# A change to a kernel

A Trainium2 kernel in Tile for eight cores. Each change is traced through the code before it is run; then its result is given, and at the end why.

## The inputs

From the reference program:

~~~python
D_MODEL = 1024
BATCH = 1
SEQ = 512
DEPTH = 2
EXPAND = 2
BRANCH = EXPAND * D_MODEL
N_HEADS = 16
QK_HALF = 64
V_DIM = 2 * QK_HALF
QK_WIDTH = N_HEADS * 2 * QK_HALF
N_MIXERS = 2
CHUNK = 128
SGU_GROUPS = 16
SGU_GROUP_DIM = BRANCH // SGU_GROUPS
N_BUCKETS = 32
MAX_DISTANCE = 128
Q_BLOCK = 128
EPS = 1e-6
N_ATTN = (DEPTH + 1) // 2
N_SGU = DEPTH // 2
kernel_name = "hybrid_diffattn_chunked_sgu"
_drawn_inputs = setup_float32
def setup_float32(seed: int = 0) -> dict:
    key = jax.random.key(0)
    ks = jax.random.split(key, 17)
    f32 = jnp.float32
    n = lambda k, shape, s: jax.random.normal(k, shape, f32) * s
    return {
        "x": n(ks[0], (BATCH, SEQ, D_MODEL), 1.0),
        "rel_bias": n(ks[1], (N_BUCKETS, N_HEADS), 0.5),
        "attn_norm": 1.0 + n(ks[2], (N_ATTN, D_MODEL), 0.02),
        "attn_w_in": n(ks[3], (N_ATTN, D_MODEL, 2 * QK_WIDTH + 2 * BRANCH), D_MODEL ** -0.5),
        "attn_lam_q1": n(ks[4], (N_ATTN, QK_HALF), 0.1),
        "attn_lam_k1": n(ks[5], (N_ATTN, QK_HALF), 0.1),
        "attn_lam_q2": n(ks[6], (N_ATTN, QK_HALF), 0.1),
        "attn_lam_k2": n(ks[7], (N_ATTN, QK_HALF), 0.1),
        "attn_subln": 1.0 + n(ks[8], (N_ATTN, V_DIM), 0.02),
        "attn_w_out": n(ks[9], (N_ATTN, BRANCH, D_MODEL), BRANCH ** -0.5),
        "sgu_norm": 1.0 + n(ks[10], (N_SGU, D_MODEL), 0.02),
        "sgu_w_in": n(ks[11], (N_SGU, D_MODEL, 3 * BRANCH), D_MODEL ** -0.5),
        "sgu_v_norm": 1.0 + n(ks[12], (N_SGU, BRANCH), 0.02),
        "sgu_w_s": n(ks[13], (N_SGU, SGU_GROUPS, CHUNK, CHUNK), CHUNK ** -0.5),
        "sgu_b_s": 1.0 + n(ks[14], (N_SGU, SGU_GROUPS, CHUNK), 0.02),
        "sgu_w_out": n(ks[15], (N_SGU, BRANCH, D_MODEL), BRANCH ** -0.5),
        "final_norm": 1.0 + n(ks[16], (D_MODEL,), 0.02),
    }
def setup_float32(seed=0):
    import zlib
    import numpy as np
    out = dict(_drawn_inputs(seed))
    spreads = {}
    factors = {'attn_lam_k1': 3.421,
     'attn_lam_q2': 3.625,
     'attn_subln': 5.257,
     'sgu_norm': 3.438,
     'sgu_v_norm': 8.0,
     'sgu_b_s': 6.214,
     'final_norm': 2.856}
    for name, (base, spread) in spreads.items():
        noise = np.random.default_rng([zlib.crc32(name.encode()), seed]).standard_normal(out[name].shape)
        drawn = base * np.exp(spread * noise) if base else spread * noise
        out[name] = __import__('jax').numpy.asarray(drawn.astype(out[name].dtype))
    for name, factor in factors.items():
        out[name] = (out[name] * factor).astype(out[name].dtype)
    return out
def setup_inputs():
    return {k: jnp.asarray(v).astype(jnp.bfloat16) for k, v in setup_float32(0).items()}
~~~

## The kernel

This version passes the check below.

~~~python
import math
import numpy as np
import concourse.bass as bass
from concourse import mybir
AF = mybir.ActivationFunctionType
OP = mybir.AluOpType
AX = mybir.AxisListType
BF = mybir.dt.bfloat16
F32 = mybir.dt.float32
CORE = ("core_a", "core_b", "hbm")
ALL = [list(range(8))]
EPS = 1e-6
def input_shard_spec():
    return {
        "rel_bias": (None, CORE),
        "sgu_v_norm": (None, CORE),
        "sgu_w_s": (None, CORE, None, None),
        "sgu_b_s": (None, CORE, None),
    }
def _bucket(n):
    if n < 16:
        return n
    big = 16 + int(np.float32(np.log(np.float32(n) / np.float32(16))) / np.float32(math.log(8.0)) * np.float32(16))
    return min(big, 31)
def kernel(tc, ins, outs):
    nc = tc.nc
    V, S, G, T, SP = nc.vector, nc.scalar, nc.gpsimd, nc.tensor, nc.sync
    import ml_dtypes
    cst = np.zeros((128, 384), np.float32)
    cst[:, 0:128] = np.eye(128)
    cst[:, 128:256] = np.eye(128)[::-1]
    cst[:, 256:384] = np.triu(np.ones((128, 128)))
    oh = np.zeros((33, 640), np.float32)
    for j in range(640):
        n = 511 - j
        if n >= 0:
            oh[_bucket(n), j] = 1.0
        else:
            oh[32, j] = 1.0
    cst_d = nc.inline_tensor(cst.astype(ml_dtypes.bfloat16), name="cst_tab")
    oh_d = nc.inline_tensor(oh.astype(ml_dtypes.bfloat16), name="oh_tab")
    rb_d = nc.dram_tensor("rb_scratch", [2, 640], BF)
    I32 = mybir.dt.int32
    lam_init = 0.8 - 0.6 * math.exp(0.0)
    with tc.sbuf_pool(name="sb", bufs=1) as sb, tc.sbuf_pool(name="wk", bufs=3) as wk, \
         tc.psum_pool(name="ps", bufs=8) as psp:
        def t(name, shape, dt=BF):
            return sb.tile(shape, dt, name=name)
        def ps(name, shape, dt=F32, tag="P"):
            return psp.tile(shape, dt, name=name, tag=tag, bufs={"P": 3, "S": 3, "O": 2}[tag])
        yA = [t(f"yA{h}", [128, 8, 64]) for h in range(2)]
        hA = [t(f"hA{i}", [128, 4, 8, 64]) for i in range(2)]
        vss = t("vss", [128, 8, 4], F32)
        R2 = t("R2", [128, 8, 64])
        zA = [t(f"zA{h}", [128, 8, 64]) for h in range(2)]
        fin_all = t("fin_all", [64, 8, 1024])
        shared = [*yA, *hA, R2, vss, *zA, fin_all]
        with tc.collective(replica_groups=ALL, shared_outs=[s[:] for s in shared], sems=9) as cc, \
                tc.manual_schedule():
            sem = iter(cc.sems)
            def a2a(dst, src):
                s = next(sem)
                inc = cc.remote_dma_broadcast_einops(dst[:], src, remote_sem=s, rearrange="R p (S f) -> S p R f")
                cc.wait_inc(s, inc, acquire=[dst[:]])
            def ag(dst, src, pat="R p f -> S p R f"):
                s = next(sem)
                inc = cc.remote_dma_broadcast_einops(dst[:], src, remote_sem=s, repeat=pat)
                cc.wait_inc(s, inc, acquire=[dst[:]])
            def after(d, other):
                tc.add_manual_dep(d.ins, other.ins.name, mybir.DependencyInfo(
                    mybir.DependencyClass.Sync, mybir.DependencyReason.DATA), reason="keep the link free")
            xs = t("xs", [128, 4, 1024])
            C = t("C", [128, 384])
            ident, Jm, triT = C[:, 0:128], C[:, 128:256], C[:, 256:384]
            ohs = t("ohs", [33, 640])
            tab = t("tab", [33, 2])
            grow = t("grow", [27, 128])
            lv = t("lv", [1, 4, 64])
            warmt = t("warmt", [128, 128])
            jkt = t("jkt", [128, 1024])
            dex = t("dex", [128, 1], F32)
            dsq = t("dsq", [128, 1], F32)
            V.memset(warmt[:], 0.0)
            V.memset(tab[32:33, :], -1e30)
            SP.dma_start(out=C[:], in_=cst_d[:])
            for i in range(3):
                (SP if i == 1 else S).dma_start(out=xs[:, i, :], in_=ins["x"][0, i * 128:(i + 1) * 128, :])
            S.activation(dex[:], warmt[:, 0:1], AF.Tanh)
            SP.dma_start(out=ohs[:], in_=oh_d[:])
            SP.dma_start(out=tab[0:32, :], in_=ins["rel_bias"][:, :])
            pid = SP.partition_id()
            G.dma_start(out=grow[0:8, :], in_=ins["attn_norm"][0].rearrange("(k p) -> k p", p=128))
            for i, nm_ in enumerate(["attn_lam_q1", "attn_lam_q2", "attn_lam_k1", "attn_lam_k2"]):
                G.dma_start(out=lv[:, i, :], in_=ins[nm_][:, :])
            ones = t("ones", [128, 128])
            G.memset(ones[:], 1.0)
            onef = t("onef", [128, 128], F32)
            G.memset(onef[:], 1.0)
            epst = t("epst", [128, 1], F32)
            G.memset(epst[:], EPS)
            exps = t("exps", [128, 4, 4], F32)
            for i, e in enumerate((-0.5, 0.5, -1.0, -2.0)):
                G.memset(exps[:, i, :], e)
            ptmp = t("ptmp", [128, 4], F32)
            def gpow(out, in_, add, e):
                p, n = in_.shape[0], in_.shape[1]
                if add is not None:
                    G.tensor_scalar(ptmp[0:p, 0:n], in_, add, None, OP.add)
                    in_ = ptmp[0:p, 0:n]
                G.tensor_tensor(out, in_, exps[0:p, (-0.5, 0.5, -1.0, -2.0).index(e), 0:n], OP.pow)
            wi = ins["attn_w_in"][0].rearrange("(k p) (s c) -> p k s c", p=128, c=256)
            w = sb.tile([128, 4, 8, 256], BF, name="w", tag="w")
            def load_w(s, a, b):
                return SP.dma_start(out=w[:, s, a:b, :], in_=wi[:, a:b, bass.ds(pid + 8 * s, 1), :])
            wl = [load_w(0, 0, 4), load_w(0, 4, 8)]
            SP.dma_start(out=xs[:, 3, :], in_=ins["x"][0, 384:512, :])
            for s_ in range(1, 4):
                for a_ in (0, 4):
                    wl.append(load_w(s_, a_, a_ + 4))
                    if s_ > 1 or a_:
                        after(wl[-1], wl[-3])
            def warm(n):
                wt_ = ps("warm", [128, 128])
                for _ in range(n):
                    T.matmul(wt_[:], warmt[:], warmt[:], start=True, stop=True)
            warm(24)
            rsb = t("rsb", [2, 640])
            gc = t("gc", [128, 27], F32)
            Gp = t("Gp", [128, 2, 512])
            Gb = t("Gb", [128, 2, 512])
            hT = t("hT", [128, 8, 512])
            ss = t("ss", [128, 4], F32)
            rs = t("rs", [128, 4], F32)
            dR = t("dR", [128, 4, 128], F32)
            hG = t("hG", [128, 8, 512])
            def load_block(i):
                for hf in range(2):
                    tp = ps("tp", [128, 4, 128], BF, tag="PS"[hf])
                    for k in range(4):
                        T.transpose(tp[:, k, :], xs[:, i, (hf * 4 + k) * 128:(hf * 4 + k + 1) * 128], ident)
                    dst = hT[:, hf * 4:hf * 4 + 4, i * 128:(i + 1) * 128]
                    if hf == 0:
                        V.tensor_copy(dst, tp[:])
                    else:
                        S.activation(dst, tp[:], AF.Copy)
            def gfold(r):
                for k in range(8):
                    V.tensor_scalar(hG[:, k, r:r + 256], hT[:, k, r:r + 256], gc[:, k:k + 1], None, OP.mult)
            grs = {}
            def gram(i):
                grs[i] = ps("gr", [128, 128], tag="O")
                for k in range(8):
                    blk_ = hT[:, k, i * 128:(i + 1) * 128]
                    T.matmul(grs[i][:], blk_, blk_, start=(k == 0), stop=(k == 7))
            def ssum(i):
                V.scalar_tensor_tensor(jkt[:, 0:128], grs[i][:], 1.0 / 1024, ident, OP.mult, OP.mult,
                                       accum_out=ss[:, i:i + 1])
            def rstd(a, b):
                gpow(rs[:, a:b], ss[:, a:b], EPS, -0.5)
                for i in range(a, b):
                    V.tensor_scalar(dR[:, i, :], ident, rs[:, i:i + 1], None, OP.mult)
            load_block(0)
            gps = ps("gps", [128, 8], BF, tag="O")
            T.transpose(gps[:], grow[0:8, :], ident[0:8, 0:8])
            V.tensor_copy(gc[:, 0:8], gps[:])
            load_block(1)
            gfold(0)
            for a, b in ((0, 512), (512, 640)):
                rp = ps("rp", [2, 512], tag="O")
                T.matmul(rp[:, 0:b - a], tab[:, :], ohs[:, a:b], start=True, stop=True)
                S.activation(rsb[:, a:b], rp[:, 0:b - a], AF.Copy)
            rv = rsb[:]
            for h in range(2):
                src = rsb[h:h + 1, :]
                S.dma_start(out=Gp[:, h, :], in_=bass.AP(src.tensor, src.offset, [list(src.ap[0]), [1, 128], [1, 512]]))
            load_block(2)
            qT = [t(f"qT{h}", [128, 512]) for h in range(2)]
            kT = [t(f"kT{h}", [128, 512]) for h in range(2)]
            vs = t("vs", [128, 4, 256])
            sg = t("sg", [128, 4, 256])
            R = t("R", [128, 512], F32)
            pq = [ps("pj", [128, 512]) for h in range(2)]
            def qproj(r, kh):
                for h in range(2):
                    for k in range(kh * 4, kh * 4 + 4):
                        T.matmul(pq[h][:, r:r + 256], w[:, 0, k, h * 128:(h + 1) * 128], hG[:, k, r:r + 256],
                                 start=(k == 0), stop=(k == 7))
            def kproj(h):
                pj = ps("pj", [128, 512])
                for k in range(8):
                    T.matmul(pj[:], w[:, 1, k, h * 128:(h + 1) * 128], hG[:, k, :], start=(k == 0), stop=(k == 7))
                return pj
            def qe(h):
                V.scalar_tensor_tensor(qT[h][:], pq[h][:], 0.125, R[:], OP.mult, OP.mult)
            def ke(h, pj):
                V.tensor_tensor(kT[h][:], pj[:], R[:], OP.mult)
            def proj_v(b):
                pj = ps("pjv", [128, 256])
                for k in range(8):
                    T.matmul(pj[:], hG[:, k, b * 128:(b + 1) * 128], w[:, 2, k, :], start=(k == 0), stop=(k == 7))
                S.activation(vs[:, b, :], pj[:], AF.Copy, scale=rs[:, b:b + 1])
            def gate(b):
                pj = ps("pjg", [128, 256])
                for k in range(8):
                    T.matmul(pj[:], hG[:, k, b * 128:(b + 1) * 128], w[:, 3, k, :], start=(k == 0), stop=(k == 7))
                th = wk.tile([128, 256], F32, name="th", bufs=2)
                S.activation(th[:], pj[:], AF.Tanh, scale=hrs[:, b:b + 1])
                V.scalar_tensor_tensor(sg[:, b, :], th[:], 1.0, pj[:], OP.add, OP.mult)
            nm = t("nm", [128, 2, 4, 2], F32)
            ll = t("ll", [128, 2, 4, 2], F32)
            rl = t("rl", [128, 2, 4], F32)
            Ps, dgs, pts, aTs, ops = {}, {}, {}, {}, {}
            def SM(h, i):
                n = (i + 1) * 128
                P = wk.tile([128, 2, 512], BF, name="P", bufs=4)
                Ps[h, i] = P
                sps_ = []
                for f in range(2):
                    sp = ps("sp", [128, 512], tag="S")
                    lo, hi = 64 * f, 64 * f + 64
                    T.matmul(sp[:, 0:n], qT[h][lo:hi, i * 128:(i + 1) * 128], kT[h][lo:hi, 0:n], start=True, stop=True)
                    sps_.append(sp)
                for f in range(2):
                    sS = wk.tile([128, 512], F32, name="sS", bufs=4)
                    V.tensor_tensor_reduce(sS[:, 0:n], sps_[f][:, 0:n], Gb[:, h, 512 - n:512], -1.0, 3e38, OP.add, OP.min,
                                           nm[:, h, i, f:f + 1])
                    S.activation(P[:, f, 0:n], sS[:, 0:n], AF.Exp, scale=-1.0, bias=nm[:, h, i, f:f + 1],
                                 accum_out=ll[:, h, i, f:f + 1])
            def CF(h, i, eng):
                l1, l2 = ll[:, h, i, 0:1], ll[:, h, i, 1:2]
                dg = wk.tile([128, 128], BF, name="dg", bufs=4)
                V.reciprocal(rl[:, h, i:i + 1], l2)
                V.tensor_scalar(B1[:, h, i:i + 1], l1, l1, ems[:, i:i + 1], OP.mult, OP.mult)
                eng.tensor_scalar(dg[:], idn[:], rl[:, h, i:i + 1], l1, OP.mult, OP.mult)
                dgs[h, i] = dg
            def PT(h, i, eng):
                n = (i + 1) * 128
                P, dg = Ps[h, i], dgs[h, i]
                pt = ps("pt", [128, 512])
                for j in range(i + 1):
                    T.matmul(pt[:, j * 128:(j + 1) * 128], P[:, 0, j * 128:(j + 1) * 128], ident, start=True, stop=False)
                    T.matmul(pt[:, j * 128:(j + 1) * 128], P[:, 1, j * 128:(j + 1) * 128], dg[:], start=False, stop=True)
                aT = wk.tile([128, 512], BF, name="aT", bufs=4)
                if eng is S:
                    S.activation(aT[:, 0:n], pt[:, 0:n], AF.Copy)
                else:
                    V.tensor_copy(aT[:, 0:n], pt[:, 0:n])
                aTs[h, i] = aT
            def AV(h, i):
                o = ps("o", [128, 128], tag="O")
                ops[h, i] = o
                for j in range(i + 1):
                    T.matmul(o[:], aTs[h, i][:, j * 128:(j + 1) * 128], vs[:, j, h * 128:(h + 1) * 128],
                             start=(j == 0), stop=(j == i))
                S.activation(jkt[:, 0:128], o[:], AF.Square, scale=sms[:, i:i + 1], accum_out=oss[:, h, i:i + 1])
                gpow(orr[:, h, i:i + 1], oss[:, h, i:i + 1], B1[:, h, i:i + 1], -0.5)
            oss = t("oss", [128, 2, 4], F32)
            orr = t("orr", [128, 2, 4], F32)
            B1 = t("B1", [128, 2, 4], F32)
            yT = [t(f"yT{h}", [128, 512]) for h in range(2)]
            ys = {}
            def Y(h, i):
                y = wk.tile([128, 128], BF, name="y", bufs=4)
                V.scalar_tensor_tensor(y[:], ops[h, i][:], orr[:, h, i:i + 1],
                                       sg[:, i, h * 128:(h + 1) * 128], OP.mult, OP.mult)
                ys[h, i] = y
            def YT(h, i, eng):
                yp = ps("yp", [128, 128], BF)
                T.transpose(yp[:], ys[h, i][:], ident)
                if eng is S:
                    S.activation(yT[h][:, i * 128:(i + 1) * 128], yp[:], AF.Copy, scale=gsub[:])
                else:
                    V.tensor_scalar(yT[h][:, i * 128:(i + 1) * 128], yp[:], gsub[:], None, OP.mult)
            qproj(0, 0)
            gram(0)
            gram(1)
            ssum(0)
            load_block(3)
            ssum(1)
            gfold(256)
            qproj(0, 1)
            gram(2)
            ssum(2)
            rstd(0, 3)
            qproj(256, 0)
            gram(3)
            ssum(3)
            rstd(3, 4)
            Rp = ps("Rp", [128, 512], tag="S")
            Rq = ps("Rq", [128, 128], tag="S")
            for i in range(3):
                T.matmul(Rp[:, i * 128:(i + 1) * 128], onef[:], dR[:, i, :], start=True, stop=True)
            S.activation(R[:, 0:384], Rp[:, 0:384], AF.Copy)
            qproj(256, 1)
            T.matmul(Rq[:], onef[:], dR[:, 3, :], start=True, stop=True)
            S.activation(R[:, 384:512], Rq[:], AF.Copy)
            for a, b, nm_ in ((8, 16, "sgu_norm"), (25, 27, "sgu_v_norm")):
                SP.dma_start(out=grow[a:b, :], in_=ins[nm_][0].rearrange("(k p) -> k p", p=128))
            SP.dma_start(out=grow[16:24, :], in_=ins["final_norm"].rearrange("(k p) -> k p", p=128))
            SP.dma_start(out=grow[24:25, :], in_=ins["attn_subln"][:, :])
            lp = t("lp", [1, 2, 64], F32)
            V.tensor_tensor(lp[:], lv[:, 0:2, :], lv[:, 2:4, :], OP.mult)
            ls = t("ls", [1, 2], F32)
            V.tensor_reduce(ls[:], lp[:], AX.X, OP.add)
            le = t("le", [1, 2], F32)
            S.activation(le[:], ls[:], AF.Exp)
            nl1 = t("nl1", [1, 1], F32)
            G.tensor_tensor(nl1[:], le[:, 1:2], le[:, 0:1], OP.subtract)
            G.tensor_scalar(nl1[:], nl1[:], -lam_init, None, OP.add)
            hrs = t("hrs", [128, 4], F32)
            G.tensor_scalar(hrs[:], rs[:], 0.5, None, OP.mult)
            ms = t("ms", [128, 4], F32)
            G.tensor_scalar(ms[:], ss[:], EPS, 1.0 / 128, OP.add, OP.mult)
            ems = t("ems", [128, 4], F32)
            G.tensor_scalar(ems[:], ms[:], 128 * EPS, None, OP.mult)
            sms = t("sms", [128, 4], F32)
            gpow(sms[:], ms[:], None, 0.5)
            qe(0)
            pk0 = kproj(0)
            qe(1)
            ke(0, pk0)
            gf = ps("gf", [128, 512], tag="S")
            T.matmul(gf[:], Jm, Gp[:, 0, :], start=True, stop=True)
            S.activation(Gb[:, 0, :], gf[:], AF.Copy)
            proj_v(0)
            SM(0, 3)
            nlp = ps("nlp", [128, 1], tag="O")
            T.matmul(nlp[:], onef[0:1, :], nl1[:], start=True, stop=True)
            nlam = t("nlam", [128, 1], F32)
            V.tensor_copy(nlam[:], nlp[:])
            idn = t("idn", [128, 128], F32)
            V.tensor_scalar(idn[:], ident, nlam[:], None, OP.mult)
            pk1 = kproj(1)
            SM(0, 2)
            ke(1, pk1)
            CF(0, 3, G)
            gp2 = ps("gps2", [128, 27], BF, tag="O")
            T.transpose(gp2[:], grow[:], ident[0:27, 0:27])
            V.tensor_copy(gc[:, 8:27], gp2[:, 8:27])
            gsub = t("gsub", [128, 1], F32)
            G.tensor_scalar(gsub[:], gc[:, 24:25], 0.5 * (1.0 - lam_init), None, OP.mult)
            proj_v(1)
            SM(0, 1)
            CF(0, 2, G)
            gf = ps("gf", [128, 512], tag="P")
            T.matmul(gf[:], Jm, Gp[:, 1, :], start=True, stop=True)
            S.activation(Gb[:, 1, :], gf[:], AF.Copy)
            proj_v(2)
            SM(0, 0)
            CF(0, 1, G)
            proj_v(3)
            SM(1, 3)
            CF(0, 0, G)
            PT(0, 3, S)
            gate(3)
            SM(1, 2)
            CF(1, 3, G)
            PT(0, 2, S)
            AV(0, 3)
            gate(2)
            SM(1, 1)
            CF(1, 2, G)
            PT(0, 1, S)
            AV(0, 2)
            Y(0, 3)
            gate(1)
            SM(1, 0)
            CF(1, 1, V)
            PT(0, 0, S)
            AV(0, 1)
            Y(0, 2)
            gate(0)
            CF(1, 0, V)
            PT(1, 3, S)
            AV(0, 0)
            Y(0, 1)
            YT(0, 3, V)
            PT(1, 2, V)
            AV(1, 3)
            Y(0, 0)
            YT(0, 2, S)
            YT(0, 1, V)
            PT(1, 1, V)
            AV(1, 2)
            Y(1, 3)
            YT(0, 0, S)
            a2a(yA[0], yT[0][:])
            PT(1, 0, V)
            AV(1, 1)
            Y(1, 2)
            YT(1, 3, S)
            AV(1, 0)
            Y(1, 1)
            YT(1, 2, V)
            Y(1, 0)
            YT(1, 1, S)
            YT(1, 0, V)
            a2a(yA[1], yT[1][:])
            xm = t("xm", [64, 1024])
            SP.dma_start(out=xm[:], in_=ins["x"][0].rearrange("(r p) d -> p r d", p=64)[:, bass.ds(pid, 1), :])
            woh = [t(f"wo{h}", [128, 8, 1024]) for h in range(2)]
            wod = ins["attn_w_out"][0].rearrange("(r h p) d -> p r h d", p=128, h=2)
            bulk = []
            def blk(out, in_, gate_on=None):
                d = SP.dma_start(out=out, in_=in_)
                if len(bulk) >= 2:
                    after(d, bulk[-2])
                if gate_on is not None:
                    after(d, gate_on)
                bulk.append(d)
            for h in range(2):
                for q in range(4):
                    blk(woh[h][:, q * 2:q * 2 + 2, :], wod[:, q * 2:q * 2 + 2, h, :])
            wsr = t("wsr", [128, 2, 128])
            SP.dma_start(out=wsr[:], in_=ins["sgu_w_s"][0].rearrange("g t s -> t g s"))
            bsr = t("bsr", [1, 256])
            SP.dma_start(out=bsr[:], in_=ins["sgu_b_s"][:, :, :].rearrange("o g t -> o (g t)"))
            si = ins["sgu_w_in"][0].rearrange("(k p) (s c) -> p k s c", p=128, c=256)
            w2 = t("w2", [128, 3, 8, 256])
            for s in (1, 2, 0):
                blk(w2[:, s, :, :], si[:, :, bass.ds(pid + 8 * s, 1), :])
            wph = [t("wp0", [128, 8, 1024]), sb.tile([128, 8, 1024], BF, name="wp1", tag="w")]
            wpd = ins["sgu_w_out"][0].rearrange("(r h p) d -> p r h d", p=128, h=2)
            for q in range(2):
                blk(wph[0][:, q * 2:q * 2 + 2, :], wpd[:, q * 2:q * 2 + 2, 0, :])
            def outproj(wt, act, h, evac):
                for hf in range(2):
                    acc = ps("acc", [128, 256])
                    for o in range(4):
                        oc = hf * 4 + o
                        for r in range(8):
                            T.matmul(acc[:, o * 64:(o + 1) * 64], wt[h][:, r, oc * 128:(oc + 1) * 128], act[:, r, :],
                                     start=(r == 0), stop=(r == 7))
                    evac(hf, acc)
            xT = t("xT", [128, 512])
            xp = ps("xp", [128, 512], BF)
            for k in range(8):
                T.transpose(xp[:, k * 64:(k + 1) * 64], xm[:, k * 128:(k + 1) * 128], ident[0:64, 0:64])
            S.activation(xT[:], xp[:], AF.Copy)
            Gs = t("Gs", [128, 8, 64])
            Gf = t("Gf", [128, 8, 64])
            gv = t("gv", [128, 2], F32)
            x1p = t("x1p", [128, 512], F32)
            x1 = t("x1", [128, 512], F32)
            def half(x, hf):
                return x[:, hf * 256:hf * 256 + 256]
            def ev0(hf, acc):
                V.tensor_tensor(half(x1p, hf), acc[:], half(xT, hf), OP.add)
            outproj(woh, yA[0], 0, ev0)
            V.tensor_scalar(gv[:], gc[:, 25:27], 0.5, None, OP.mult)
            V.tensor_copy(Gs[:], gc[:, 8:16].unsqueeze(2).broadcast_to([128, 8, 64]))
            V.tensor_copy(Gf[:], gc[:, 16:24].unsqueeze(2).broadcast_to([128, 8, 64]))
            Gsf, Gff = Gs[:].rearrange("p k f -> p (k f)"), Gf[:].rearrange("p k f -> p (k f)")
            sq = t("sq", [128, 512])
            xg = t("xg", [128, 512], F32)
            S.activation(dsq[:], onef[:, 0:1], AF.Sqrt)
            h2 = t("h2", [128, 8, 64])
            h2f = h2[:].rearrange("p k f -> p (k f)")
            def ev1(hf, acc):
                V.tensor_tensor(half(x1, hf), acc[:], half(x1p, hf), OP.add)
                S.activation(half(sq, hf), half(x1, hf), AF.Square)
                V.tensor_tensor(half(h2f, hf), half(x1, hf), half(Gsf, hf), OP.mult)
                ag(hA[hf], h2[:, hf * 4:hf * 4 + 4, :], "R p k f -> S p k R f")
            outproj(woh, yA[1], 1, ev1)
            sps = ps("sps", [128, 64], tag="O")
            for k in range(8):
                T.matmul(sps[:], ones[:], sq[:, k * 64:(k + 1) * 64], start=(k == 0), stop=(k == 7))
            r1f = t("r1f", [128, 64], F32)
            S.activation(r1f[:], sps[:], AF.Sqrt, scale=1.0 / 1024, bias=epst[:])
            r1g = t("r1g", [128, 64])
            with nc.allow_low_precision("row scale of a bf16 operand"):
                V.reciprocal(r1g[:], r1f[:])
            ag(R2, r1g[:])
            S.activation(dex[:], r1f[:, 0:1], AF.Tanh)
            R2f = R2[:].rearrange("p r f -> p (r f)")
            def hsl(k, r0, r1):
                return hA[k // 4][:, k % 4, r0:r1, :].rearrange("p r f -> p (r f)")
            wT = t("wT", [128, 2, 128])
            wtp = ps("wtp", [128, 2, 128], BF)
            for g in range(2):
                T.transpose(wtp[:, g, :], wsr[:, g, :], ident)
            V.tensor_tensor(wT[:], wtp[:], triT.unsqueeze(1).broadcast_to([128, 2, 128]), OP.mult)
            bp = ps("bp", [128, 256])
            T.matmul(bp[:], ones[0:1, :], bsr[:], start=True, stop=True)
            bB = t("bB", [128, 256])
            S.activation(bB[:], bp[:], AF.Copy, scale=0.5)
            warm(20)
            vr = t("vr", [128, 4, 256])
            vsum = t("vsum", [128, 4], F32)
            vps = [ps("vp", [128, 256], tag="PPPS"[b]) for b in range(4)]
            arrived = None
            for k0 in (0, 4):
                for b in range(4):
                    for k in range(k0, k0 + 4):
                        mm = T.matmul(vps[b][:], hsl(k, 2 * b, 2 * b + 2), w2[:, 1, k, :], start=(k == 0), stop=(k == 7))
                        if k0 == 4 and arrived is None:
                            arrived = mm
            hN = hT
            for i in range(2):
                V.tensor_tensor(hN[:, 4 * i:4 * i + 2, :], hA[i][:, 0:2, :, :].rearrange("p k r f -> p k (r f)"),
                                R2f.unsqueeze(1).broadcast_to([128, 2, 512]), OP.mult)
                V.tensor_tensor(hN[:, 4 * i + 2:4 * i + 4, :], hA[i][:, 2:4, :, :].rearrange("p k r f -> p k (r f)"),
                                R2f.unsqueeze(1).broadcast_to([128, 2, 512]), OP.mult)
            for b in range(4):
                V.tensor_copy(vr[:, b, :], vps[b][:])
                S.activation(jkt[:, 0:256], vps[b][:], AF.Square, accum_out=vsum[:, b:b + 1])
            ag(vss, vsum[:])
            for q in range(2, 6):
                blk(wph[q // 4][:, q % 4 * 2:q % 4 * 2 + 2, :], wpd[:, q % 4 * 2:q % 4 * 2 + 2, q // 4, :], arrived if q == 2 else None)
            for q in range(6, 8):
                blk(wph[q // 4][:, q % 4 * 2:q % 4 * 2 + 2, :], wpd[:, q % 4 * 2:q % 4 * 2 + 2, q // 4, :])
            rsn = ps("rsn", [128, 4], tag="O")
            for b in range(4):
                T.matmul(rsn[:, b:b + 1], R2f[0:1, b * 128:(b + 1) * 128], ones[0:1, 0:1], start=True, stop=True)
            e2 = t("e2", [128, 4], F32)
            S.activation(e2[:], rsn[:], AF.Copy)
            gpow(e2[:], e2[:], None, -2.0)
            G.tensor_scalar(e2[:], e2[:], EPS, None, OP.mult)
            zT = [t(f"zT{g}", [128, 512]) for g in range(2)]
            def gate2(g):
                gp = ps("gp", [128, 512])
                for k in range(8):
                    T.matmul(gp[:], w2[:, 2, k, g * 128:(g + 1) * 128], hN[:, k, :], start=(k == 0), stop=(k == 7))
                th = wk.tile([128, 512], F32, name="th2", tag="sS", bufs=4)
                S.activation(th[:], gp[:], AF.Tanh, scale=0.5)
                m = wk.tile([128, 512], BF, name="mm", bufs=2)
                V.scalar_tensor_tensor(m[:], th[:], 1.0, gp[:], OP.add, OP.mult)
                return m
            def u_(g, evac):
                for hf in range(2):
                    up = ps("up", [128, 256])
                    for k in range(8):
                        T.matmul(up[:], w2[:, 0, k, g * 128:(g + 1) * 128], hN[:, k, hf * 256:hf * 256 + 256],
                                 start=(k == 0), stop=(k == 7))
                    evac(hf, up)
            def mix(g):
                yp = ps("yps", [128, 4, 128])
                for b in range(4):
                    T.matmul(yp[:, b, :], vr[:, b, g * 128:(g + 1) * 128], wT[:, g, :], start=True, stop=True)
                yb = t(f"yb{g}", [128, 4, 128])
                V.scalar_tensor_tensor(yb[:], yp[:], gv[:, g:g + 1],
                                       bB[:, g * 128:(g + 1) * 128].unsqueeze(1).broadcast_to([128, 4, 128]),
                                       OP.mult, OP.add)
                return yb[:].rearrange("p b f -> p (b f)")
            mA = gate2(0)
            um = t("um", [128, 512])
            u_(0, lambda hf, up: V.tensor_tensor(half(um, hf), up[:], half(mA, hf), OP.mult))
            vst = t("vst", [128, 4], F32)
            V.tensor_reduce(vst[:], vss[:].rearrange("p r b -> p b r"), AX.X, OP.add)
            vrs = t("vrs", [128, 4], F32)
            V.scalar_tensor_tensor(vst[:], vst[:], 1.0 / 2048, e2[:], OP.mult, OP.add)
            gpow(vrs[:], vst[:], None, -0.5)
            for b in range(4):
                V.tensor_scalar(vr[:, b, :], vr[:, b, :], vrs[:, b:b + 1], None, OP.mult)
            mB = gate2(1)
            yb0 = mix(0)
            V.tensor_tensor(zT[0][:], yb0, um[:], OP.mult)
            a2a(zA[0], zT[0][:])
            yb1 = mix(1)
            ym = t("ym", [128, 512])
            V.tensor_tensor(ym[:], yb1, mB[:], OP.mult)
            u_(1, lambda hf, up: V.tensor_tensor(half(zT[1], hf), up[:], half(ym, hf), OP.mult))
            a2a(zA[1], zT[1][:])
            x2p = x1p
            x2 = xg
            sq2, x2g = sq, t("x2g", [128, 512])
            outproj(wph, zA[0], 0, lambda hf, acc: V.tensor_tensor(half(x2p, hf), acc[:], half(x1, hf), OP.add))
            warm(8)
            def ev3(hf, acc):
                V.tensor_tensor(half(x2, hf), acc[:], half(x2p, hf), OP.add)
                S.activation(half(sq2, hf), half(x2, hf), AF.Square)
                V.tensor_tensor(half(x2g, hf), half(x2, hf), half(Gff, hf), OP.mult)
            outproj(wph, zA[1], 1, ev3)
            sp2 = ps("sp2", [64, 1])
            fps = []
            for hf in range(2):
                fp = ps("fp", [64, 512], BF)
                fps.append(fp)
                for k in range(4):
                    kk = hf * 4 + k
                    T.transpose(fp[:, k * 128:(k + 1) * 128], x2g[:, kk * 64:(kk + 1) * 64], ident)
                for k in range(4):
                    kk = hf * 4 + k
                    T.matmul(sp2[:], sq2[:, kk * 64:(kk + 1) * 64], ones[:, 0:1], start=(kk == 0), stop=(kk == 7))
            m3 = t("m3", [64, 1], F32)
            S.activation(m3[:], sp2[:], AF.Copy, scale=1.0 / 1024)
            r3 = t("r3", [64, 1], F32)
            gpow(r3[:], m3[:], EPS, -0.5)
            fin = xm
            S.activation(fin[:, 512:1024], fps[1][:], AF.Copy, scale=r3[:])
            V.tensor_scalar(fin[:, 0:512], fps[0][:], r3[:], None, OP.mult)
            ag(fin_all, fin[:])
            SP.dma_start(out=outs[0][0].rearrange("(r p) d -> p r d", p=64), in_=fin_all[:])
~~~

## The check

Each version is built for the chip and then run in the instruction-level simulator with its race detector on. The run must end, and the outputs must be finite and agree with the reference within bounds. A version can fail by a data race, a semaphore race, a deadlock, NaN or inf, wrong values, a read of memory that it has not written, or a refusal by the build. The simulator fills memory that was never written with NaN and refuses most reads of bytes that still belong to an earlier tile. Tile gives a tile its slot at its first write; tiles of one tag take their slots in the order in which the code first writes them, while other ready work may be reordered; a deadlock over slots is found when the kernel is built. The race detector takes semaphore waits and drains, with what follows from them, as order. Queue order serves between TensorE's matmuls and transposes, except in the row-tile case below; on another engine it does not order a compute instruction's write after an earlier compute instruction's read, whatever the distance. It also counts as data races, when nothing orders them, two engines on one PSUM bank and 32-partition quadrant, reads included; two matmuls from different row tiles of one tiling mode into one bank and quadrant; and two Pool instructions in which different Q7 cores both read or both write the same 16 partitions, the cores being counted from each operand's start partition. A wait on an engine's compute instruction covers its earlier compute instructions. Most reads of SBUF or PSUM bytes last written under another tensor's name are refused, padding included.

## Change 1, to the kernel above

~~~diff
--- before.py
+++ after.py
@@ -69,7 +69,7 @@
             def after(d, other):
                 tc.add_manual_dep(d.ins, other.ins.name, mybir.DependencyInfo(
                     mybir.DependencyClass.Sync, mybir.DependencyReason.DATA), reason="keep the link free")
-            xs = t("xs", [128, 4, 1024])
+            xs = sb.tile([128, 4, 1024], BF, name="xs", tag="xs")
             C = t("C", [128, 384])
             ident, Jm, triT = C[:, 0:128], C[:, 128:256], C[:, 256:384]
             ohs = t("ohs", [33, 640])
@@ -82,6 +82,11 @@
             dsq = t("dsq", [128, 1], F32)
             V.memset(warmt[:], 0.0)
             V.memset(tab[32:33, :], -1e30)
+            gx1 = t("gx1", [1, 1024])
+            Gx = t("Gx", [128, 1024])
+            oner = t("oner", [1, 128])
+            V.memset(oner[:], 1.0)
+            SP.dma_start(out=gx1[:], in_=ins["attn_norm"][:, :])
             SP.dma_start(out=C[:], in_=cst_d[:])
             for i in range(3):
                 (SP if i == 1 else S).dma_start(out=xs[:, i, :], in_=ins["x"][0, i * 128:(i + 1) * 128, :])
@@ -89,7 +94,6 @@
             SP.dma_start(out=ohs[:], in_=oh_d[:])
             SP.dma_start(out=tab[0:32, :], in_=ins["rel_bias"][:, :])
             pid = SP.partition_id()
-            G.dma_start(out=grow[0:8, :], in_=ins["attn_norm"][0].rearrange("(k p) -> k p", p=128))
             for i, nm_ in enumerate(["attn_lam_q1", "attn_lam_q2", "attn_lam_k1", "attn_lam_k2"]):
                 G.dma_start(out=lv[:, i, :], in_=ins[nm_][:, :])
             ones = t("ones", [128, 128])
@@ -123,57 +127,62 @@
                 wt_ = ps("warm", [128, 128])
                 for _ in range(n):
                     T.matmul(wt_[:], warmt[:], warmt[:], start=True, stop=True)
-            warm(24)
+            warm(20)
+            gxp = [ps("gxp", [128, 512], tag="PS"[i]) for i in range(2)]
+            for i in range(2):
+                T.matmul(gxp[i][:], oner[:], gx1[:, i * 512:(i + 1) * 512], start=True, stop=True)
+            V.tensor_copy(Gx[:, 0:512], gxp[0][:])
+            S.activation(Gx[:, 512:1024], gxp[1][:], AF.Copy)
+            warm(8)
             rsb = t("rsb", [2, 640])
             gc = t("gc", [128, 27], F32)
             Gp = t("Gp", [128, 2, 512])
             Gb = t("Gb", [128, 2, 512])
             hT = t("hT", [128, 8, 512])
+            hG = t("hG", [128, 8, 512])
             ss = t("ss", [128, 4], F32)
             rs = t("rs", [128, 4], F32)
             dR = t("dR", [128, 4, 128], F32)
-            hG = t("hG", [128, 8, 512])
-            def load_block(i):
+            tps = {}
+            def xg_(i):
+                return hT[:, 2 * i:2 * i + 2, :].rearrange("p k f -> p (k f)")
+            def gmul(i):
+                V.tensor_tensor(xg_(i), xs[:, i, :], Gx[:], OP.mult)
+            def square(i):
+                S.activation(jkt[:], xs[:, i, :], AF.Square, scale=1.0 / 32, accum_out=ss[:, i:i + 1])
+            def turn(i):
                 for hf in range(2):
-                    tp = ps("tp", [128, 4, 128], BF, tag="PS"[hf])
+                    tps[i, hf] = tp = ps("tp", [128, 4, 128], BF, tag="PS"[hf])
                     for k in range(4):
-                        T.transpose(tp[:, k, :], xs[:, i, (hf * 4 + k) * 128:(hf * 4 + k + 1) * 128], ident)
-                    dst = hT[:, hf * 4:hf * 4 + 4, i * 128:(i + 1) * 128]
-                    if hf == 0:
-                        V.tensor_copy(dst, tp[:])
-                    else:
-                        S.activation(dst, tp[:], AF.Copy)
-            def gfold(r):
-                for k in range(8):
-                    V.tensor_scalar(hG[:, k, r:r + 256], hT[:, k, r:r + 256], gc[:, k:k + 1], None, OP.mult)
-            grs = {}
-            def gram(i):
-                grs[i] = ps("gr", [128, 128], tag="O")
-                for k in range(8):
-                    blk_ = hT[:, k, i * 128:(i + 1) * 128]
-                    T.matmul(grs[i][:], blk_, blk_, start=(k == 0), stop=(k == 7))
-            def ssum(i):
-                V.scalar_tensor_tensor(jkt[:, 0:128], grs[i][:], 1.0 / 1024, ident, OP.mult, OP.mult,
-                                       accum_out=ss[:, i:i + 1])
+                        T.transpose(tp[:, k, :], xg_(i)[:, (hf * 4 + k) * 128:(hf * 4 + k + 1) * 128], ident)
+            def turned(i, hf):
+                dst = hG[:, hf * 4:hf * 4 + 4, i * 128:(i + 1) * 128]
+                if hf == 0:
+                    V.tensor_copy(dst, tps[i, hf][:])
+                else:
+                    S.activation(dst, tps[i, hf][:], AF.Copy)
             def rstd(a, b):
                 gpow(rs[:, a:b], ss[:, a:b], EPS, -0.5)
                 for i in range(a, b):
                     V.tensor_scalar(dR[:, i, :], ident, rs[:, i:i + 1], None, OP.mult)
-            load_block(0)
-            gps = ps("gps", [128, 8], BF, tag="O")
-            T.transpose(gps[:], grow[0:8, :], ident[0:8, 0:8])
-            V.tensor_copy(gc[:, 0:8], gps[:])
-            load_block(1)
-            gfold(0)
+            square(0)
+            gmul(0)
+            turn(0)
+            gmul(1)
+            turned(0, 0)
+            turned(0, 1)
+            turn(1)
+            gmul(2)
+            turned(1, 0)
+            turned(1, 1)
             for a, b in ((0, 512), (512, 640)):
                 rp = ps("rp", [2, 512], tag="O")
                 T.matmul(rp[:, 0:b - a], tab[:, :], ohs[:, a:b], start=True, stop=True)
                 S.activation(rsb[:, a:b], rp[:, 0:b - a], AF.Copy)
-            rv = rsb[:]
             for h in range(2):
                 src = rsb[h:h + 1, :]
                 S.dma_start(out=Gp[:, h, :], in_=bass.AP(src.tensor, src.offset, [list(src.ap[0]), [1, 128], [1, 512]]))
-            load_block(2)
+            square(1)
             qT = [t(f"qT{h}", [128, 512]) for h in range(2)]
             kT = [t(f"kT{h}", [128, 512]) for h in range(2)]
             vs = t("vs", [128, 4, 256])
@@ -194,66 +203,67 @@
                 V.scalar_tensor_tensor(qT[h][:], pq[h][:], 0.125, R[:], OP.mult, OP.mult)
             def ke(h, pj):
                 V.tensor_tensor(kT[h][:], pj[:], R[:], OP.mult)
-            def proj_v(b):
-                pj = ps("pjv", [128, 256])
+            pvs = {}
+            def proj_n(s_, b):
+                pvs[s_, b] = pj = ps("pjv", [128, 256])
                 for k in range(8):
-                    T.matmul(pj[:], hG[:, k, b * 128:(b + 1) * 128], w[:, 2, k, :], start=(k == 0), stop=(k == 7))
-                S.activation(vs[:, b, :], pj[:], AF.Copy, scale=rs[:, b:b + 1])
+                    T.matmul(pj[:], hG[:, k, b * 128:(b + 1) * 128], w[:, s_, k, :], start=(k == 0), stop=(k == 7))
+            def v_(b):
+                S.activation(vs[:, b, :], pvs[2, b][:], AF.Copy, scale=rs[:, b:b + 1])
             def gate(b):
-                pj = ps("pjg", [128, 256])
-                for k in range(8):
-                    T.matmul(pj[:], hG[:, k, b * 128:(b + 1) * 128], w[:, 3, k, :], start=(k == 0), stop=(k == 7))
                 th = wk.tile([128, 256], F32, name="th", bufs=2)
-                S.activation(th[:], pj[:], AF.Tanh, scale=hrs[:, b:b + 1])
-                V.scalar_tensor_tensor(sg[:, b, :], th[:], 1.0, pj[:], OP.add, OP.mult)
+                S.activation(th[:], pvs[3, b][:], AF.Tanh, scale=hrs[:, b:b + 1])
+                V.scalar_tensor_tensor(sg[:, b, :], th[:], 1.0, pvs[3, b][:], OP.add, OP.mult)
             nm = t("nm", [128, 2, 4, 2], F32)
             ll = t("ll", [128, 2, 4, 2], F32)
             rl = t("rl", [128, 2, 4], F32)
-            Ps, dgs, pts, aTs, ops = {}, {}, {}, {}, {}
-            def SM(h, i):
+            sps_, Ps, sSs, dgs, pts, aTs, ops = {}, {}, {}, {}, {}, {}, {}
+            def SC(h, i):
                 n = (i + 1) * 128
-                P = wk.tile([128, 2, 512], BF, name="P", bufs=4)
-                Ps[h, i] = P
-                sps_ = []
                 for f in range(2):
-                    sp = ps("sp", [128, 512], tag="S")
+                    sps_[h, i, f] = sp = ps("sp", [128, 512], tag="S")
                     lo, hi = 64 * f, 64 * f + 64
                     T.matmul(sp[:, 0:n], qT[h][lo:hi, i * 128:(i + 1) * 128], kT[h][lo:hi, 0:n], start=True, stop=True)
-                    sps_.append(sp)
+            def MX(h, i):
+                n = (i + 1) * 128
                 for f in range(2):
-                    sS = wk.tile([128, 512], F32, name="sS", bufs=4)
-                    V.tensor_tensor_reduce(sS[:, 0:n], sps_[f][:, 0:n], Gb[:, h, 512 - n:512], -1.0, 3e38, OP.add, OP.min,
-                                           nm[:, h, i, f:f + 1])
-                    S.activation(P[:, f, 0:n], sS[:, 0:n], AF.Exp, scale=-1.0, bias=nm[:, h, i, f:f + 1],
+                    sSs[h, i, f] = sS = wk.tile([128, 512], F32, name="sS", bufs=4)
+                    V.tensor_tensor_reduce(sS[:, 0:n], sps_[h, i, f][:, 0:n], Gb[:, h, 512 - n:512], -1.0, 3e38,
+                                           OP.add, OP.min, nm[:, h, i, f:f + 1])
+            def EX(h, i):
+                n = (i + 1) * 128
+                Ps[h, i] = P = wk.tile([128, 2, 512], BF, name="P", bufs=4)
+                for f in range(2):
+                    S.activation(P[:, f, 0:n], sSs[h, i, f][:, 0:n], AF.Exp, scale=-1.0, bias=nm[:, h, i, f:f + 1],
                                  accum_out=ll[:, h, i, f:f + 1])
             def CF(h, i, eng):
                 l1, l2 = ll[:, h, i, 0:1], ll[:, h, i, 1:2]
-                dg = wk.tile([128, 128], BF, name="dg", bufs=4)
+                dgs[h, i] = dg = wk.tile([128, 128], BF, name="dg", bufs=4)
                 V.reciprocal(rl[:, h, i:i + 1], l2)
-                V.tensor_scalar(B1[:, h, i:i + 1], l1, l1, ems[:, i:i + 1], OP.mult, OP.mult)
                 eng.tensor_scalar(dg[:], idn[:], rl[:, h, i:i + 1], l1, OP.mult, OP.mult)
-                dgs[h, i] = dg
-            def PT(h, i, eng):
-                n = (i + 1) * 128
+                G.tensor_scalar(B1[:, h, i:i + 1], l1, l1, ems[:, i:i + 1], OP.mult, OP.mult)
+            def PT(h, i):
                 P, dg = Ps[h, i], dgs[h, i]
-                pt = ps("pt", [128, 512])
+                pts[h, i] = pt = ps("pt", [128, 512])
                 for j in range(i + 1):
                     T.matmul(pt[:, j * 128:(j + 1) * 128], P[:, 0, j * 128:(j + 1) * 128], ident, start=True, stop=False)
                     T.matmul(pt[:, j * 128:(j + 1) * 128], P[:, 1, j * 128:(j + 1) * 128], dg[:], start=False, stop=True)
-                aT = wk.tile([128, 512], BF, name="aT", bufs=4)
+            def EV(h, i, eng):
+                n = (i + 1) * 128
+                aTs[h, i] = aT = wk.tile([128, 512], BF, name="aT", bufs=4)
                 if eng is S:
-                    S.activation(aT[:, 0:n], pt[:, 0:n], AF.Copy)
+                    S.activation(aT[:, 0:n], pts[h, i][:, 0:n], AF.Copy)
                 else:
-                    V.tensor_copy(aT[:, 0:n], pt[:, 0:n])
-                aTs[h, i] = aT
+                    V.tensor_copy(aT[:, 0:n], pts[h, i][:, 0:n])
             def AV(h, i):
-                o = ps("o", [128, 128], tag="O")
-                ops[h, i] = o
+                ops[h, i] = o = ps("o", [128, 128], tag="O")
                 for j in range(i + 1):
                     T.matmul(o[:], aTs[h, i][:, j * 128:(j + 1) * 128], vs[:, j, h * 128:(h + 1) * 128],
                              start=(j == 0), stop=(j == i))
-                S.activation(jkt[:, 0:128], o[:], AF.Square, scale=sms[:, i:i + 1], accum_out=oss[:, h, i:i + 1])
-                gpow(orr[:, h, i:i + 1], oss[:, h, i:i + 1], B1[:, h, i:i + 1], -0.5)
+            def ST(h, i, eng):
+                o, sq_, b1 = ops[h, i], oss[:, h, i:i + 1], B1[:, h, i:i + 1]
+                S.activation(jkt[:, 0:128], o[:], AF.Square, scale=sms[:, i:i + 1], accum_out=sq_)
+                gpow(orr[:, h, i:i + 1], sq_, b1, -0.5)
             oss = t("oss", [128, 2, 4], F32)
             orr = t("orr", [128, 2, 4], F32)
             B1 = t("B1", [128, 2, 4], F32)
@@ -272,28 +282,25 @@
                 else:
                     V.tensor_scalar(yT[h][:, i * 128:(i + 1) * 128], yp[:], gsub[:], None, OP.mult)
             qproj(0, 0)
-            gram(0)
-            gram(1)
-            ssum(0)
-            load_block(3)
-            ssum(1)
-            gfold(256)
+            turn(2)
+            turned(2, 0)
+            turned(2, 1)
             qproj(0, 1)
-            gram(2)
-            ssum(2)
+            square(2)
+            gmul(3)
+            turn(3)
             rstd(0, 3)
-            qproj(256, 0)
-            gram(3)
-            ssum(3)
-            rstd(3, 4)
+            turned(3, 0)
+            turned(3, 1)
             Rp = ps("Rp", [128, 512], tag="S")
             Rq = ps("Rq", [128, 128], tag="S")
+            qproj(256, 0)
+            square(3)
             for i in range(3):
                 T.matmul(Rp[:, i * 128:(i + 1) * 128], onef[:], dR[:, i, :], start=True, stop=True)
             S.activation(R[:, 0:384], Rp[:, 0:384], AF.Copy)
+            rstd(3, 4)
             qproj(256, 1)
-            T.matmul(Rq[:], onef[:], dR[:, 3, :], start=True, stop=True)
-            S.activation(R[:, 384:512], Rq[:], AF.Copy)
             for a, b, nm_ in ((8, 16, "sgu_norm"), (25, 27, "sgu_v_norm")):
                 SP.dma_start(out=grow[a:b, :], in_=ins[nm_][0].rearrange("(k p) -> k p", p=128))
             SP.dma_start(out=grow[16:24, :], in_=ins["final_norm"].rearrange("(k p) -> k p", p=128))
@@ -322,77 +329,117 @@
             gf = ps("gf", [128, 512], tag="S")
             T.matmul(gf[:], Jm, Gp[:, 0, :], start=True, stop=True)
             S.activation(Gb[:, 0, :], gf[:], AF.Copy)
-            proj_v(0)
-            SM(0, 3)
+            proj_n(2, 0)
+            SC(0, 3)
+            v_(0)
+            MX(0, 3)
+            EX(0, 3)
             nlp = ps("nlp", [128, 1], tag="O")
             T.matmul(nlp[:], onef[0:1, :], nl1[:], start=True, stop=True)
+            pk1 = kproj(1)
+            SC(0, 2)
             nlam = t("nlam", [128, 1], F32)
             V.tensor_copy(nlam[:], nlp[:])
             idn = t("idn", [128, 128], F32)
             V.tensor_scalar(idn[:], ident, nlam[:], None, OP.mult)
-            pk1 = kproj(1)
-            SM(0, 2)
+            MX(0, 2)
+            EX(0, 2)
+            gf = ps("gf", [128, 512], tag="S")
+            T.matmul(gf[:], Jm, Gp[:, 1, :], start=True, stop=True)
+            proj_n(2, 1)
+            SC(0, 1)
+            CF(0, 3, G)
             ke(1, pk1)
-            CF(0, 3, G)
+            MX(0, 1)
+            v_(1)
+            EX(0, 1)
+            proj_n(2, 2)
+            SC(0, 0)
+            PT(0, 3)
+            S.activation(Gb[:, 1, :], gf[:], AF.Copy)
+            v_(2)
+            CF(0, 2, G)
+            MX(0, 0)
+            EV(0, 3, S)
+            EX(0, 0)
+            proj_n(2, 3)
+            SC(1, 3)
+            PT(0, 2)
+            CF(0, 1, G)
+            MX(1, 3)
+            EV(0, 2, V)
+            v_(3)
+            EX(1, 3)
             gp2 = ps("gps2", [128, 27], BF, tag="O")
             T.transpose(gp2[:], grow[:], ident[0:27, 0:27])
             V.tensor_copy(gc[:, 8:27], gp2[:, 8:27])
             gsub = t("gsub", [128, 1], F32)
             G.tensor_scalar(gsub[:], gc[:, 24:25], 0.5 * (1.0 - lam_init), None, OP.mult)
-            proj_v(1)
-            SM(0, 1)
-            CF(0, 2, G)
-            gf = ps("gf", [128, 512], tag="P")
-            T.matmul(gf[:], Jm, Gp[:, 1, :], start=True, stop=True)
-            S.activation(Gb[:, 1, :], gf[:], AF.Copy)
-            proj_v(2)
-            SM(0, 0)
-            CF(0, 1, G)
-            proj_v(3)
-            SM(1, 3)
+            proj_n(3, 3)
+            AV(0, 3)
+            SC(1, 2)
+            PT(0, 1)
             CF(0, 0, G)
-            PT(0, 3, S)
+            MX(1, 2)
+            EV(0, 1, V)
             gate(3)
-            SM(1, 2)
+            ST(0, 3, S)
+            EX(1, 2)
+            proj_n(3, 2)
+            AV(0, 2)
+            SC(1, 1)
+            PT(0, 0)
             CF(1, 3, G)
-            PT(0, 2, S)
-            AV(0, 3)
+            MX(1, 1)
+            Y(0, 3)
+            EV(0, 0, V)
             gate(2)
-            SM(1, 1)
+            ST(0, 2, S)
+            EX(1, 1)
+            proj_n(3, 1)
+            AV(0, 1)
+            SC(1, 0)
+            PT(1, 3)
             CF(1, 2, G)
-            PT(0, 1, S)
-            AV(0, 2)
-            Y(0, 3)
+            MX(1, 0)
+            Y(0, 2)
+            EV(1, 3, S)
             gate(1)
-            SM(1, 0)
+            ST(0, 1, S)
+            EX(1, 0)
+            proj_n(3, 0)
+            AV(0, 0)
+            PT(1, 2)
             CF(1, 1, V)
-            PT(0, 0, S)
-            AV(0, 1)
-            Y(0, 2)
+            Y(0, 1)
+            EV(1, 2, V)
             gate(0)
+            ST(0, 0, S)
             CF(1, 0, V)
-            PT(1, 3, S)
-            AV(0, 0)
-            Y(0, 1)
-            YT(0, 3, V)
-            PT(1, 2, V)
+            YT(0, 3, S)
             AV(1, 3)
+            PT(1, 1)
+            YT(0, 2, S)
             Y(0, 0)
-            YT(0, 2, S)
-            YT(0, 1, V)
-            PT(1, 1, V)
+            EV(1, 1, V)
+            ST(1, 3, S)
+            PT(1, 0)
+            YT(0, 1, S)
+            EV(1, 0, V)
             AV(1, 2)
-            Y(1, 3)
             YT(0, 0, S)
             a2a(yA[0], yT[0][:])
-            PT(1, 0, V)
+            ST(1, 2, S)
+            Y(1, 3)
             AV(1, 1)
+            ST(1, 1, S)
             Y(1, 2)
+            AV(1, 0)
+            ST(1, 0, S)
+            Y(1, 1)
+            Y(1, 0)
             YT(1, 3, S)
-            AV(1, 0)
-            Y(1, 1)
             YT(1, 2, V)
-            Y(1, 0)
             YT(1, 1, S)
             YT(1, 0, V)
             a2a(yA[1], yT[1][:])
@@ -440,8 +487,8 @@
             Gs = t("Gs", [128, 8, 64])
             Gf = t("Gf", [128, 8, 64])
             gv = t("gv", [128, 2], F32)
-            x1p = t("x1p", [128, 512], F32)
-            x1 = t("x1", [128, 512], F32)
+            X3 = sb.tile([128, 4, 512], F32, name="X3", tag="xs")
+            x1p, x1, xg = X3[:, 0, :], X3[:, 1, :], X3[:, 2, :]
             def half(x, hf):
                 return x[:, hf * 256:hf * 256 + 256]
             def ev0(hf, acc):
@@ -452,7 +499,6 @@
             V.tensor_copy(Gf[:], gc[:, 16:24].unsqueeze(2).broadcast_to([128, 8, 64]))
             Gsf, Gff = Gs[:].rearrange("p k f -> p (k f)"), Gf[:].rearrange("p k f -> p (k f)")
             sq = t("sq", [128, 512])
-            xg = t("xg", [128, 512], F32)
             S.activation(dsq[:], onef[:, 0:1], AF.Sqrt)
             h2 = t("h2", [128, 8, 64])
             h2f = h2[:].rearrange("p k f -> p (k f)")
~~~

### Trace

1. The hunks in order.
   - `xs` moves to `tag="xs"`.
   - `gx1`, `Gx` and `oner` are added, with a DMA of `attn_norm` into `gx1`.
   - The DMA `G.dma_start(out=grow[0:8, :], ...)` is removed.
   - `gxp` tiles are added on tags P and S, and `warm(24)` becomes `warm(20)` plus `warm(8)`.
   - `load_block`, `gfold`, `gram` and `ssum` become `gmul`, `square`, `turn` and `turned`. `hT` holds x·g, and `hG` is filled by transposes.
   - The early `gps` transpose and the copy into `gc[:, 0:8]` are removed.
   - `SM`, `PT`, `AV`, `proj_v` and `gate` are split into `SC`, `MX`, `EX`, `EV`, `ST`, `proj_n` and `v_`. `B1` moves to `G`.
   - The prologue is reordered. Two lines are removed: `T.matmul(Rq[:], onef[:], dR[:, 3, :], ...)` and `S.activation(R[:, 384:512], Rq[:], AF.Copy)`.
   - The attention schedule is reordered, and the second `gf` moves to tag S.
   - `x1p`, `x1` and `xg` become slices of `X3` on tag `xs`.

2. Tag `xs`: `xs` takes 4·1024·2 = 8192 bytes per partition and `X3` takes 4·512·4 = 8192. `X3` is first written by `ev0`. The last readers of `xs` are `gmul(3)` and `square(3)`, both far earlier in the code, so one slot serves both. The slices `X3[:, 0, :]` and so on are [128, 512], which `half` cuts into 256 columns. No overlap in life is found.

3. Space: `x1p`, `x1` and `xg` give up 3·2 KiB. `gx1`, `Gx` and `oner` take 2 + 2 + 0.25 KiB. The sum falls.

4. New input path: `oner` [1,128] and `gx1` [1,512] give a [128,512] fp32 output, one 2 KiB bank. `Gx` is written in two halves by `V` and `S`. `xg_(i)` views `hT[:, 2i:2i+2, :]` as 1024 contiguous elements, matching `xs[:, i, :]`. `turned` fills `hG[:, hf*4:hf*4+4, i*128:(i+1)*128]` for i = 0..3 and hf = 0, 1, so all of `hG` is written. `square(i)` with scale 1/32 yields the sum of x²/1024, the same mean as before. `qproj(0, 0)` needs blocks 0 and 1, and both were turned earlier.

5. Could tag P (3 slots) deadlock? First writes run: warm, `gxp[0]`, warm, tp(0,0), tp(1,0), pq0, pq1, tp(2,0), tp(3,0), pk0. tp(2,0) can take the slot of tp(1,0), whose reader `turned(1, 0)` comes before. tp(3,0) takes that of tp(2,0), after `turned(2, 0)`. pk0 takes that of tp(3,0). Later, `proj_n(2,2)` and `PT(0,3)` follow `ke(1, pk1)` and `v_(1)`. Each further pair follows the `EV` and `v_` or `gate` of the pair before. At the end the `YT` tiles interleave with `EV(1, 1, V)` and `EV(1, 0, V)`. No cycle is found.

6. Tag S (3 slots): `gxp[1]`, tp(0,1), tp(1,1), tp(2,1), tp(3,1), Rp, gf, sp(0,3)×2, sp(0,2)×2, the second gf, sp(0,1)×2, sp(0,0)×2. At `SC(0, 0)` the second gf is still unread in code order, but `MX(0, 1)` has freed two slots. Its reader on `S` needs only work already issued before `SC(0, 0)`. `SC(1, 3)` comes after both `MX(0, 0)` and the copy into `Gb[:, 1, :]`. `SC(1, 2)`, `SC(1, 1)` and `SC(1, 0)` each follow the previous `MX`. Closed.

7. Tag O (2 slots): rp, rp, nlp, gps2, then o(0,3), o(0,2), and so on. `AV(0, 1)` needs o(0,3), which `ST(0, 3, S)` and `Y(0, 3)` have read by then. `AV(1, 3)` follows `Y(0, 1)`, `AV(1, 2)` follows `Y(0, 0)`, `AV(1, 1)` follows `Y(1, 3)`, and `AV(1, 0)` follows `Y(1, 2)`. In `wk`, the fifth `P` tile (1,3) follows `PT(0, 3)`, and the fifth `sS` follows `EX(0, 3)`. No deadlock.

8. Who writes `R` now? The only writer left is `S.activation(R[:, 0:384], Rp[:, 0:384], AF.Copy)`, fed by `for i in range(3)`. `rstd(3, 4)` still writes `dR[:, 3, :]`, but no matmul reads it. `Rq = ps("Rq", [128, 128], tag="S")` stays as a name that nothing writes or reads. The hunk offsets across the omitted stretch agree (old 322, new 329, a shift of 7 on both sides), so no line there restores the write. No later hunk names `Rq` or `R[:, 384:512]`.

9. Who reads it? `qe(0)` runs `V.scalar_tensor_tensor(qT[h][:], pq[h][:], 0.125, R[:], ...)` over all 512 columns. `ke` reads `R[:]` too. `R` has its own tag in a one-buffer pool, and columns 384 to 511 (512 bytes per partition) are never written by anything under that name. The read is certain on every schedule. The simulator holds NaN there.

10. Who writes `grow[0:8, :]` now? Its DMA is gone. The remaining loads fill rows 8–16, 25–27, 16–24 and 24–25. `T.transpose(gp2[:], grow[:], ident[0:27, 0:27])` still reads all 27 rows, so rows 0–7 are a second read of unwritten bytes. Only `gc[:, 8:27]` is copied out. The Trainium skill describes the transpose as a matmul with identity as one operand (page "TensorE: Matmul & The Clock Gate").

11. Other places: `B1` on `G` is written in `CF` and read by `gpow` in `ST`, both under tracked tile accesses. `idn` is written before `CF(0, 3, G)`. `ke(1, pk1)` comes before `SC(1, 3)`. `gate(3)` comes before `Y(0, 3)`. `Gb[:, 1, :]` comes before `MX(1, 3)`. These hold.

12. Weighing: no slot cycle or illegal operand is found at build. The first fault in program order is `qe(0)` reading `R[:, 384:512]`, which nothing writes. The read of `grow[0:8, :]` follows, but only `gc[:, 8:27]` is copied out. The forecast is a failure by a read of memory never written.

Verdict before the run: it reads memory that it has not written, or goes out of bounds (chance of passing: 2 in 100).

### Result

The version read memory that it had not written, or went out of bounds.

~~~text
concourse.bass_interp.WorkerFailure: Worker process crashed during simulation: 1 (exit code 1), 2 (exit code 1), 3 (exit code 1), 4 (exit code 1), 5 (exit code 1), 6 (exit code 1), 7 (exit code 1), 8 (exit code 1)
Worker 1 raised RuntimeError: Attempt to read data for sbuf tensor R_257 (id: 49) accessed memory that's partially uninitialized
(The other workers' errors are in this exception's `raised`, and on stderr.)
~~~

## Trying a fix

Steps 8 and 9 found this: the message's `R_257` is `R`, whose columns 384 to 511 nothing writes before `qe(0)`. The repair restores the `Rq` matmul and copy. `grow[0:8, :]` is cleared as well, since the transpose reads all 27 rows.

~~~diff
--- before.py
+++ after.py
@@ -87,4 +87,5 @@
             oner = t("oner", [1, 128])
             V.memset(oner[:], 1.0)
+            V.memset(grow[0:8, :], 0.0)
             SP.dma_start(out=gx1[:], in_=ins["attn_norm"][:, :])
             SP.dma_start(out=C[:], in_=cst_d[:])
@@ -302,4 +303,6 @@
             rstd(3, 4)
             qproj(256, 1)
+            T.matmul(Rq[:], onef[:], dR[:, 3, :], start=True, stop=True)
+            S.activation(R[:, 384:512], Rq[:], AF.Copy)
             for a, b, nm_ in ((8, 16, "sgu_norm"), (25, 27, "sgu_v_norm")):
                 SP.dma_start(out=grow[a:b, :], in_=ins[nm_][0].rearrange("(k p) -> k p", p=128))
~~~

`R` is now written in full before `qe(0)`, after `rstd(3, 4)` fills `dR[:, 3, :]`. The transpose into `gp2` reads only written rows, and columns 0 to 7 of its output stay unused. `Rq` adds one tag S tile between `Rp` and `gf`; its reader comes at once, so the three slots still suffice. No SBUF is added. The remaining risk is a hidden race or ordering fault in the reordered attention schedule, where the recount finds none. Chance of passing: 86 in 100.

The patched version passed the check.

The run confirms that writing `R[:, 384:512]` ends the refusal, and that the extra tag S tile causes no slot deadlock; the patched version was not run on a chip. The two restored lines cure the fault and give up only two removed lines of the change. The clearing of `grow[0:8, :]` feeds only columns that nothing copies out.

## Why change 1 failed

The rule that decides the case comes from the check's text and the message: a VectorE instruction's read of bytes never written, as in `qe(0)`, is refused. Before the change, the matmul into `Rq` and its copy protected the full-width reads in `qe` and `ke`.

A chip would be harmed too. The code gives those columns no value, so leftover SBUF bytes would multiply the queries and keys of block 3 and reach the output. That is not run.

The trace in hindsight. The forecast was right. Steps 8 and 9 decided it.

The second unwritten read, that of `grow[0:8, :]` in steps 10 and 12, is in the code as well, but it feeds only columns that nothing copies out. No printed run reports it: the failing run stopped at `R`, and the patched version clears those rows.

The patched version's run also bears out the slot and space findings of steps 2, 3, 5, 6 and 7, with the `Rq` tile now written on tag S.

To carry over. When a schedule is reordered and blocks move, list for every tile the column ranges still written and compare them with the widest read; a tile name such as `Rq` that is left declared but never written, or a `dR` slice left unread, points at a lost write.
